# A change to a kernel

A Trainium2 kernel in Tile. Each change is traced through the code before it is run; then its result is given, and at the end why.

## The inputs

From the reference program:

~~~python
D_MODEL = 2048
BATCH = 1
SEQ = 256
DEPTH = 1
CHUNK = 64
Q_BLOCK = 128
N_MEM = 256
EPS = 1e-6
D_FF = 5504
MLA_HEADS = 8
QK_NOPE = 128
QK_ROPE = 64
V_HEAD = 128
Q_LORA = 512
KV_LORA = 256
ROPE_THETA = 10000.0
RWKV_HEADS = 16
RWKV_HEAD = 64
RWKV_WIDTH = RWKV_HEADS * RWKV_HEAD
DECAY_LORA = 64
A_LORA = 64
GATE_LORA = 128
LNX_EPS = 64e-5
MEM_HEADS = 4
MEM_HEAD = 256
N_BRANCH = 2
MLA_COLS = Q_LORA + KV_LORA + QK_ROPE
RWKV_COLS = 3 * RWKV_WIDTH + DECAY_LORA + A_LORA + GATE_LORA
GATE_COLS = N_BRANCH * D_MODEL
IN_COLS = MLA_COLS + RWKV_COLS + GATE_COLS
kernel_name = 'hybrid_mla_rwkv7_gated_macaron_layer'
~~~

The reference program's inputs, by name, type and shape:

~~~text
x: float32 [1, 256, 2048]
mem: float32 [1, 256, 2048]
positions: int32 [1, 256]
n_ffn1_pre: float32 [1, 2048]
n_ffn1_post: float32 [1, 2048]
w_ffn1_gate: float32 [1, 2048, 5504]
w_ffn1_up: float32 [1, 2048, 5504]
w_ffn1_down: float32 [1, 5504, 2048]
n_mix_pre: float32 [1, 2048]
n_mix_post: float32 [1, 2048]
w_in: float32 [1, 2048, 8256]
b_gate: float32 [1, 4096]
n_q_lat: float32 [1, 512]
w_uq: float32 [1, 512, 1536]
n_kv_lat: float32 [1, 256]
w_ukv: float32 [1, 256, 2048]
w_oa: float32 [1, 1024, 2048]
mu_shift: float32 [1, 3328]
w0: float32 [1, 1024]
w_w2: float32 [1, 64, 1024]
a0: float32 [1, 1024]
w_a2: float32 [1, 64, 1024]
w_g2: float32 [1, 128, 1024]
k_k: float32 [1, 1024]
k_a: float32 [1, 1024]
r_k: float32 [1, 16, 64]
lnx_w: float32 [1, 1024]
lnx_b: float32 [1, 1024]
w_ob: float32 [1, 1024, 2048]
w_o: float32 [1, 2048, 2048]
n_x_pre: float32 [1, 2048]
n_x_post: float32 [1, 2048]
n_mem: float32 [1, 2048]
w_cq: float32 [1, 2048, 1024]
w_ckv: float32 [1, 2048, 2048]
w_co: float32 [1, 1024, 2048]
n_ffn2_pre: float32 [1, 2048]
n_ffn2_post: float32 [1, 2048]
w_ffn2_gate: float32 [1, 2048, 5504]
w_ffn2_up: float32 [1, 2048, 5504]
w_ffn2_down: float32 [1, 5504, 2048]
~~~

## The kernel

This version passes the check below. Parts that the changes do not touch are left out, as marked.

~~~python
import math
from contextlib import ExitStack, contextmanager
import numpy as np
import concourse.bass as bass
import concourse.tile as tile
from concourse import mybir
from concourse.masks import make_identity
from concourse._compat import with_exitstack
F32 = mybir.dt.float32
F32R = mybir.dt.float32r
I32 = mybir.dt.int32
AF = mybir.ActivationFunctionType
# ... lines 13 to 15 left out
P = 128
D = 2048
T = 256
NT = T // P
KD = D // P
DFF = 5504
KF = DFF // P
# ... lines 23 to 27 left out
SKEW = 4
# ... lines 29 to 46 left out
NC = T // CHUNK
GP = 4
HEADS_G = 2 * GP
PAIRS = 2 * GP
# ... lines 51 to 56 left out
def _constants():
# ... lines 58 to 60 left out
    before = np.where(a[None, :] < 32, b[:, None] < a[None, :] % 32, b[:, None] <= a[None, :] % 32)
    out["gram"] = np.concatenate([before, np.roll(before, 32, axis=1)], axis=1).astype(np.float32)
# ... lines 63 to 68 left out
class Passage:
    def __init__(self, L, gain, spill=None):
        self.L, self.gain, self.spill = L, gain, spill
        self.wide = spill is not None
        self.h = L.hpool.tile([P, KD, 2, T], F32R, tag="hT", name="hT", bufs=1)
        flat = self.h.rearrange("p k a t -> p (k a t)")
        at = lambda i: flat[:, KD * T + i * WT : KD * T + (i + 1) * WT]
        self.slots = [(at(0), at(1)), (at(2), at(3))]
        self.ss = [L.stat.tile([P, 4], F32, tag="ss", name="ss") for _ in range(NT)]
        self.r, self.late = [], []
        self.row = L.lazy_row(lambda: self.r)
        self.parts = self.steps()
    def enter(self):
        self.manual = self.L.tc.manual_schedule(engines={mybir.EngineType.PE})
        self.manual.__enter__()
    def go(self, n):
        for _ in range(n):
            next(self.parts)
    def end(self):
        for _ in self.parts:
            pass
        self.manual.__exit__(None, None, None)
    def transposes(self, t, c, out):
        L = self.L
        s = slice(c * 512, (c + 1) * 512)
        self.moved = self.update(t, s)
        if c > 1:
            L.after(self.moved, self.tiled)
# ... lines 97 to 100 left out
    def squares(self, c, prev):
        L = self.L
        for t in range(NT):
            L.after(L.sumsq(L.X[:, t, c * 512 : (c + 1) * 512], self.ss[t][:, c : c + 1]), prev)
    def tile(self, t, c):
        L = self.L
        ts = slice(t * P, (t + 1) * P)
        pool, tag = (L.pst, "tr") if c == 0 else (L.pss, "sm")
        pts = [pool.tile([P, 2, P], F32, tag=tag, name="tr") for _ in range(2)]
        self.transposes(t, c, lambda j: pts[j % 2][:, j // 2, :])
        for j in range(4):
            k = 4 * c + j
            self.cast, self.tiled = L.split(
                pts[j % 2][:, j // 2, :], self.h[:, k, 0, ts], self.h[:, k, 1, ts], L.col(self.gain, k))
    def both(self, c):
        L = self.L
        pts = [L.pst.tile([P, 2, T], F32, tag="tr", name="tr") for _ in range(2)]
# ... lines 118 to 123 left out
    def steps(self):
# ... lines 125 to 134 left out
        if self.wide:
            self.tile(1, 1)
            for f in self.late:
                L.after(f(), self.moved)
# ... lines 139 to 148 left out
class Layer:
    def __init__(self, ctx, tc, a):
# ... lines 151 to 174 left out
        self.first = lambda: nc.scalar.activation(out=warm, in_=self.mhalf, func=AF.Copy, scale=self.mhalf)
# ... lines 176 to 178 left out
        for _ in range(SPIN):
# ... lines 180 to 193 left out
    def c(self, name, rows=P):
        o = 0
        for n, w in CST.items():
            if n == name:
                return self.cst[:rows, o : o + w]
# ... lines 199 to 217 left out
    def weave(self, hot, first, fill, second):
        at = {0: first, 1: second}
        def run(i, g):
            with self.priority(at[i]):
                v = next(g, None)
                at[i] = self.tc.cur_priority
            return v
        with self.tc.manual_schedule(engines={mybir.EngineType.PE}):
            owed = 0.0
            while (want := run(0, hot)) is not None:
                while (not want()) if callable(want) else owed < want:
                    got = run(1, fill)
                    if got is None:
                        break
                    owed += got
                owed = 0.0
            while run(1, fill) is not None:
                pass
    def after(self, ins, prev):
        same = ins.ins.engine == prev.ins.engine
        kind = mybir.DependencyClass.NoSync if same else mybir.DependencyClass.Sync
        self.tc.add_manual_dep(
            ins.ins, prev.ins.name, mybir.DependencyInfo(kind, mybir.DependencyReason.DATA), reason="order")
    def weights(self, w, nk, c0, n, feed=None, still=False, parts=False):
        nc = self.nc
        kt = WT // n
        for k in range(0, nk, kt):
            m = min(kt, nk - k)
            raw = self.wraw.tile([P, WT], F32, tag="wraw", name="wraw")
            if k in self.extra:
                hi, lo = self.extra.pop(k)
# ... lines 249 to 255 left out
            for j, stop in zip(cuts, cuts[1:]):
# ... lines 257 to 259 left out
                e = slice(j * n, (j + step) * n)
                early = feed is not None and k + j == 0
                load = (nc.scalar if early else nc.sync).dma_start(out=raw[:, e], in_=src[:, e])
                if parts and not early:
                    if feed is not None and k + j in (1, 2):
                        self.after(load, self.last_load)
# ... lines 266 to 268 left out
                with self.ahead(self.lead):
                    cast = self.last_cast = nc.scalar.copy(out=hi[:, e], in_=raw[:, e])
                    self.last_split = nc.vector.tensor_sub(
                        out=lo[:, e], in0=raw[:, e], in1=hi[:, e].bitcast(F32))
                prev = self.hold.pop(0) if self.hold else None
                if prev is not None:
                    self.after(cast, prev)
# ... lines 276 to 285 left out
    def lin_ch(self, *args):
        for _ in self.lin_ch_steps(*args):
            pass
    def lin_ch_steps(self, w, nk, c0, n, x, evac, feed=None, before=0, parts=False, spare=False):
# ... lines 290 to 292 left out
        ps = [pool.tile([P, 2, T], F32, tag=tag, name="mm") for _ in range(nt)]
        held = []
        def one(t, k, hi, lo):
            ts = slice(t * P, (t + 1) * P)
            for j in range(nt):
                s = slice(j * P, (j + 1) * P)
# ... lines 299 to 301 left out
        for k, hi, lo in self.weights(w, nk, c0, n, feed, True, parts):
            if k < before:
                held.append((k, hi, lo))
                one(0, k, hi, lo)
                yield k
                if k == before - 1:
# ... lines 308 to 311 left out
            for j in range(nt):
                s = slice(j * P, (j + 1) * P)
# ... lines 314 to 321 left out
        for j in range(nt):
            y = self.tmp.tile([P, T], F32, tag="half", name="half", bufs=2)
            low, tokens = self.plain(ps[j][:, 1, :], y)
            high, _ = self.plain(ps[j][:, 0, :], y)
            nc.scalar.copy(out=tokens, in_=low)
            nc.vector.tensor_add(tokens, tokens, high)
            evac(j, y)
    def lin_tok(self, *args):
        for _ in self.lin_tok_steps(*args):
            pass
    def lin_tok_steps(self, w, nk, c0, n, xh, xl, evac, skew=0, passage=None, before=0):
# ... lines 333 to 336 left out
        ps = [self.psm.tile([P, n], F32, tag="mm", name="mm") for _ in range(NT)]
# ... lines 338 to 345 left out
        for k, hi, lo in self.weights(w, nk, c0, n):
            if k < before:
                held.append((k, hi, lo))
                step(0, *held[-1])
                yield k
                if k == before - 1:
# ... lines 352 to 356 left out
            if k >= nk - skew:
                if passage is not None and not held:
                    passage.enter()
                held.append((k, hi, lo))
# ... lines 361 to 366 left out
        if passage is not None:
            evac(0, ps[0])
            held = [h for h in held if h[0] >= extra + 4] + [h for h in held if h[0] < extra + 4]
            for i, h in enumerate(held):
# ... lines 371 to 408 left out
    def lazy_row(self, r):
        made = []
        def get():
            if not made:
                made.append(self.row(r() if callable(r) else r))
# ... lines 414 to 419 left out
    def split(self, src, hi, lo, g=None):
# ... lines 421 to 423 left out
        return (
            nc.scalar.activation(out=hi, in_=src, func=AF.Copy, scale=g),
            nc.vector.scalar_tensor_tensor(
                out=lo, in0=src, scalar=g, in1=hi.bitcast(F32), op0=ALU.mult, op1=ALU.subtract))
    def transposed(self, src, hi, lo, gain, t, k0):
        nc = self.nc
        m = src.shape[-1] // P
        pt = self.pst.tile([P, m, P], F32, tag="tr", name="tr")
        for j in range(m):
            nc.tensor.transpose(pt[:, j, :], src[:, j * P : (j + 1) * P], self.ident)
        s = slice(t * P, (t + 1) * P)
        if isinstance(hi, list):
            self.split(pt, hi[t][:, k0 : k0 + m, :], lo[t][:, k0 : k0 + m, :])
            return
        if gain is None:
            self.split(pt, hi[:, k0 : k0 + m, s], lo[:, k0 : k0 + m, s])
            return
        for j in range(m):
            self.split(pt[:, j, :], hi[:, k0 + j, s], lo[:, k0 + j, s], self.col(gain, k0 + j))
    def pre_norm(self, gain, update):
        nc = self.nc
        h = self.hpool.tile([P, KD, 2, T], F32R, tag="hT", name="hT", bufs=1)
        hi, lo = h[:, :, 0, :], h[:, :, 1, :]
        ss = [self.stat.tile([P, 4], F32, tag="ss", name="ss") for _ in range(NT)]
        for c in range(4):
            s = slice(c * 512, (c + 1) * 512)
            pts = [self.pst.tile([P, 2, T], F32, tag="tr", name="tr") for _ in range(2)]
# ... lines 451 to 463 left out
    def pre_norm_input(self, srcT, gain, pool, squares, order=False):
        nc = self.nc
        h = pool.tile([P, KD, 2, T], F32R, tag="hT", name="hT", bufs=1)
# ... lines 467 to 472 left out
        def feed(k0, m):
# ... lines 474 to 477 left out
            if k0 and order:
                self.after(load, self.last_load)
            self.last_load = load
            while pending:
                pending.pop()()
# ... lines 483 to 485 left out
            if k0 + m == g + 4:
                pending.append(lambda x=self.xraw: square(g, x))
                if g == KD - 4:
                    pending.pop()()
# ... lines 490 to 505 left out
    def post_norm(self, lin, post, half, gain=None, spill=None):
        nc = self.nc
        y = self.hpool.tile([P, NT, D], F32, tag="big", name="y")
        ss = [self.stat.tile([P, 4], F32, tag="ss", name="ss") for _ in range(NT)]
        before = self.last_split
        r, late = {}, []
        passage = None
        def update(t, s, shared=False):
            x = self.X[:, t, s]
            if late and t == 1:
                late.pop()()
            if shared:
                nc.scalar.activation(out=y[:, t, s], in_=y[:, t, s], func=AF.Copy, scale=r[t])
# ... lines 519 to 522 left out
        for c in range(4):
# ... lines 524 to 527 left out
            s = slice(c * 512, (c + 1) * 512)
            self.after(nc.sync.dma_start(out=g, in_=post[:, s].partition_broadcast(P)), before)
            def evac(t, ps):
# ... lines 531 to 536 left out
                if passage is not None and passage.wide and t == 1:
                    passage.late.append(gained)
                elif passage is None and c == 3 and t == 1:
                    late.append(gained)
# ... lines 541 to 544 left out
    def ffn(self, normed, wg, wu, wd, post, *after):
        nc = self.nc
        passage = normed if isinstance(normed, Passage) else None
        h, row, *feed = (passage.h, passage.row) if passage else normed
        with self.tc.tile_pool(name="hid", bufs=1) as hid:
            mh = hid.tile([P, KF, T], F32R, tag="mh", name="mh")
            ml = hid.tile([P, KF, T], F32R, tag="ml", name="ml")
            def evacs(c0):
# ... lines 553 to 559 left out
                def ev_up(j, ps):
                    k = c0 // P + j
                    nc.vector.tensor_mul(gate[j], ps, gate[j])
                    self.split(gate[j], mh[:, k, :], ml[:, k, :])
                return ev_gate, ev_up
            for c0 in range(0, DFF, 256):
                n = min(256, DFF - c0)
                ev_gate, ev_up = evacs(c0)
                if c0 == 0 and passage is not None:
                    both = (self.lin_ch_steps(wg, KD, c0, n, h, ev_gate, before=4),
                            self.lin_ch_steps(wu, KD, c0, n, h, ev_up, before=4))
                    for steps in both:
                        for _ in zip(range(4), steps):
                            pass
                    passage.go(2)
                    for steps in both:
                        next(steps)
                    passage.end()
                    for k in range(4, KD + 4, 4):
                        for steps in both:
                            for _ in zip(range(4), steps):
                                pass
                    continue
                if c0 == 0:
                    third, ev_third = evacs(256)
                    both = (self.lin_ch_steps(wg, KD, 0, n, h, ev_gate, feed[0], parts=True),
                            self.lin_ch_steps(wu, KD, 0, n, h, ev_up, parts=True),
                            self.lin_ch_steps(wg, KD, 256, n, h, third, parts=True, spare=True))
                    for i, m in enumerate((1, 1, 2, 4, 4, 4)):
                        for steps in both:
                            if i == 5 and steps is both[2]:
                                feed[2]()
                            for _ in zip(range(m), steps):
                                pass
                    for steps in both:
                        for _ in steps:
                            pass
                    self.lin_ch(wu, KD, 256, n, h, ev_third)
# ... lines 598 to 603 left out
                self.lin_ch(wg, KD, c0, n, h, ev_gate)
                self.lin_ch(wu, KD, c0, n, h, ev_up)
            return self.post_norm(
                lambda c, ev, passage: self.lin_tok(
                    wd, KF, c * 512, 512, mh, ml, ev, (7 if passage else SKEW) * (c == 3), passage),
                post, True, *after)
    def rope_tables(self, tp):
# ... lines 611 to 614 left out
        self.after(nc.scalar.dma_start(out=self.inv, in_=self.a["inv"]), self.last_split)
        nc.scalar.dma_start(out=pi, in_=self.a["positions"])
        pf = tp.tile([P, NT], F32, name="pf")
        self.after(nc.vector.tensor_copy(out=pf, in_=pi), self.last_lo)
# ... lines 619 to 637 left out
    def rope(self, pool, x1, x2, o1, o2, t):
# ... lines 639 to 641 left out
        bc = lambda tb: tb[:, t, :].unsqueeze(1).broadcast_to(shape)
        cos, sin = bc(self.cos), bc(self.sin)
# ... lines 644 to 651 left out
    def latent_norm(self, pool, ps, r, n, hi, lo, gain, t):
# ... lines 653 to 659 left out
        nc.scalar.activation(out=cn[:, :n], in_=ps, func=AF.Copy, scale=q)
        self.transposed(cn[:, :n], hi, lo, gain, t, 0)
    def softmax(self, pool, sc, scale):
# ... lines 663 to 667 left out
        nc.vector.tensor_scalar_mul(mx, mx, -scale)
        p = pool.tile([P, 256], F32, tag="p", name="p", bufs=3)
        nc.scalar.activation(out=p[:, :n], in_=sc, func=AF.Exp, bias=mx, scale=scale, accum_out=sm)
# ... lines 671 to 673 left out
    def mla_latents(self, mp, pool, normed):
        nc, w_in = self.nc, self.a["w_in"]
        h, r = normed.h, normed.r
# ... lines 677 to 683 left out
        steps = self.lin_tok_steps(
            w_in, KD, 0, 512, h[:, :, 0], h[:, :, 1],
            lambda t, ps: self.latent_norm(mp, ps, r, 512, self.cqh, self.cql, "n_q_lat", t), before=BEFORE)
        for n in (5, BEFORE - 1, 2):
            for _ in zip(range(n), steps):
                pass
            normed.go(1)
        normed.end()
        self.rope_tables(pool)
        self.rw_columns(mp)
        for _ in steps:
            pass
        def ev(t, ps):
# ... lines 697 to 704 left out
            for j in range(2):
                q = slice(j * 64, j * 64 + 64)
                nc.scalar.copy(out=self.krT[q, j, t * P : (t + 1) * P], in_=pt[q])
        self.lin_tok(w_in, KD, 512, 320, h[:, :, 0], h[:, :, 1], ev)
    def mla_heads(self, pool):
# ... lines 710 to 714 left out
        for c in range(4):
            psk = [self.psm.tile([P, T], F32, tag="mm", name="mm") for _ in range(2)]
            psv = [self.psm.tile([P, T], F32, tag="mm", name="mm") for _ in range(2)]
            for k, hi, lo in self.weights(a["w_ukv"], 2, c * 512, 512):
# ... lines 719 to 722 left out
                for j in range(2):
                    s = slice(j * 256, j * 256 + P)
# ... lines 725 to 728 left out
                for t in range(NT):
                    s = slice(t * P, (t + 1) * P)
# ... lines 731 to 741 left out
        for c in range(4):
            def ev(t, ps):
# ... lines 744 to 752 left out
                s = slice(t * P, (t + 1) * P)
                nc.scalar.copy(out=self.qnT[:, 2 * c : 2 * c + 2, s], in_=pt[:, :2, :])
                nc.vector.tensor_copy(out=self.qrT[:, c, s], in_=pt[:, 2, :])
            self.lin_tok(a["w_uq"], 4, c * 384, 384, self.cqh, self.cql, ev)
    def mla_attend(self, pool):
# ... lines 758 to 762 left out
        scale = 192.0 ** -0.5
        for h in range(8):
            pt = self.pst.tile([P, 3, P], F32, tag="tr", name="tr")
            for qb in range(NT):
                n = (qb + 1) * P
                s = slice(qb * P, (qb + 1) * P)
# ... lines 769 to 773 left out
                p = self.softmax(pool, sc[:, :n], scale)
# ... lines 775 to 779 left out
            vs = slice(h * P, (h + 1) * P)
# ... lines 781 to 783 left out
    def rw_columns(self, pool):
# ... lines 785 to 792 left out
        ):
            so, n = COLS[src]
            self.after(nc.vector.tensor_scalar(
# ... lines 796 to 802 left out
    def shifted(self, pool, out, ps, row, mu, omu):
# ... lines 804 to 806 left out
        nc.scalar.activation(out=out, in_=x, func=AF.Copy, scale=omu)
        nc.vector.scalar_tensor_tensor(
            out=out[:, 1:], in0=x[:, : T - 1], scalar=mu, in1=out[:, 1:], op0=ALU.mult, op1=ALU.add)
    def rw_proj_rk(self, *args):
        for _ in self.rw_proj_rk_steps(*args):
            pass
        return self.rk
    def rw_proj_rk_steps(self, pool, normed, g, k=None, between=()):
        h, row = normed.h, normed.row
# ... lines 816 to 819 left out
        for dst, base, nm in ((k, 1856, "k"), (r, 832, "r")):
            if dst is r:
                yield from between
            for sl in range(2):
                def ev(j, ps):
                    p = 2 * sl + j
                    self.shifted(pool, dst[:, p, :], ps, row, self.col("mu_" + nm, g * GP + p), self.col2("omu_" + nm, g * GP + p))
                for _ in self.lin_ch_steps(w_in, KD, base + g * 512 + sl * 256, 256, h, ev):
                    yield 2 * CH_US
        self.rk = r, k
    def rw_proj_lora(self, pool, normed):
        h, row = normed.h, normed.row
# ... lines 832 to 834 left out
        def ev(j, ps):
# ... lines 836 to 840 left out
            else:
                nc.scalar.activation(out=dst, in_=dst, func=AF.Tanh, scale=0.5)
                nc.vector.tensor_scalar(out=dst, in0=dst, scalar1=0.5, scalar2=0.5, op0=ALU.mult, op1=ALU.add)
        self.lin_ch(self.a["w_in"], KD, 3904, 256, h, ev)
# ... lines 845 to 848 left out
    def rw_proj_v(self, mp, pool, normed):
        h, r = normed.h, normed.r
# ... lines 851 to 858 left out
        for c in range(2):
            s = slice(c * 512, (c + 1) * 512)
            mu = self.gp.tile([P, 512], F32, tag="g", name="g")
            nc.sync.dma_start(out=mu, in_=self.a["mu_v"][:, s].partition_broadcast(P))
            def ev(t, ps):
                cur = mp.tile([P, 512], F32, tag="hn", name="vc", bufs=2)
                prev = pool.tile([P, 512], F32, tag="vp", name="vp", bufs=2)
                nc.scalar.activation(out=cur, in_=ps, func=AF.Copy, scale=r[t])
                nc.gpsimd.dma_start(out=self.vraw[1 + t * P : 1 + (t + 1) * P, s], in_=cur)
                nc.gpsimd.dma_start(out=prev, in_=self.vraw[t * P : (t + 1) * P, s])
                def shift(t=t, s=s, mu=mu):
                    self.after(nc.vector.tensor_sub(prev, prev, cur), self.last_split)
                    nc.vector.tensor_mul(prev, prev, mu)
                    nc.vector.tensor_add(prev, prev, cur)
                    nc.gpsimd.dma_start(out=self.vsh[t * P : (t + 1) * P, s], in_=prev)
                self.later.append(shift)
            for k in self.lin_tok_steps(self.a["w_in"], KD, 2880 + c * 512, 512, h[:, :, 0], h[:, :, 1], ev):
                if k == 12:
                    self.do_later()
    def rw_alloc(self, pool):
        self.pad(pool, 384)
        self.ar = pool.tile([P, 2, NC, GP, 64], F32, tag="ar", name="ar")
        self.bk = pool.tile([P, 2, NC, GP, 64], F32, tag="bk", name="bk")
        self.wc = pool.tile([P, NC, PAIRS], F32, tag="wc", name="wc")
        self.osc = self.dram.tile([T, 1024], F32, name="osc")
    def rw_prep(self, pool, g, bon, ready):
# ... lines 885 to 895 stand in the diff
            for j in range(2):
                p = 2 * p2 + j
                for x in range(2):
                    q = slice(x * 64, (x + 1) * 64)
                    with self.hot():
                        nc.tensor.matmul(
                            pl[x][:, j, :], ww[q, p * P : (p + 1) * P], self.twa[q], start=True, stop=True)
            for j in range(2):
                p = 2 * p2 + j
                for x, (dst, bias) in enumerate(((lw, "hw0"), (ta, "ha0"))):
                    nc.scalar.activation(
                        out=dst[:, p, :], in_=pl[x][:, j, :], func=AF.Tanh,
                        bias=self.col2(bias, g * GP + p), scale=0.5)
        scan = pool.tile([P, NC, CHUNK], F32, tag="ww", name="scan", bufs=2)
        nc.gpsimd.memset(scan, 1.0)
        nc.gpsimd.memset(scan[:, :, 0:1], 0.0)
        scan = scan.rearrange("q c s -> q (c s)")
        yield ready
        r, k = self.rk
        for p in range(GP):
            nc.scalar.activation(out=kk[:, p, :], in_=k[:, p, :], func=AF.Copy, scale=self.col("k_k", g * GP + p))
# ... lines 917 to 921 left out
        sq = p4("sq")
        nc.scalar.activation(out=sq, in_=kk, func=AF.Square)
# ... lines 924 to 926 left out
        for t in range(NT):
            for p in range(GP):
                with self.hot():
                    nc.tensor.matmul(
                        ssp[:, t, :], sq[:, p, t * P : (t + 1) * P], sel[:, p, :],
# ... lines 932 to 936 left out
        x = pool.tile([P, NT, GP, P], F32, tag="p4", name="bych", bufs=6)
# ... lines 938 to 943 left out
        for p2 in range(GP // 2):
# ... lines 945 to 950 left out
            behind(nc.vector.scalar_tensor_tensor(
                out=kk[:, 2 * p2 : 2 * p2 + 2, :], in0=kk[:, 2 * p2 : 2 * p2 + 2, :], scalar=-1.0, in1=ps,
                op0=ALU.mult, op1=ALU.mult))
        kf, rk = p4("kf"), p4("rk")
        for p in range(GP):
            pg = g * GP + p
            nc.scalar.activation(
                out=kf[:, p, :], in_=ta[:, p, :], func=AF.Identity, scale=self.col2("hka", pg),
                bias=self.col2("omhka", pg))
        nc.scalar.activation(out=ta, in_=ta, func=AF.Copy, scale=-0.5, bias=-0.5)
        for p in range(GP):
            nc.scalar.activation(
                out=rk[:, p, :], in_=r[:, p, :], func=AF.Copy, scale=self.col("r_k", g * GP + p))
        yield 2.6
        behind(nc.vector.tensor_mul(k, k, kf))
        yield 2.6
        behind(nc.vector.tensor_mul(ta, ta, kk))
        yield 2.6
        behind(nc.vector.tensor_mul(rk, rk, k))
        yield 5.2
        for t in range(NT):
            pb = self.pss.tile([P, HEADS_G], F32, tag="sm", name="pb")
            for p in range(GP):
                with self.hot():
                    nc.tensor.matmul(
                        pb, rk[:, p, t * P : (t + 1) * P], sel[:, p, :], start=(p == 0), stop=(p == GP - 1))
# ... lines 977 to 982 stand in the diff
        nc.gpsimd.memset(e1[:, :, :, 0:1], 1.0)
        nc.scalar.activation(out=e1[:, :, :, 1:], in_=v4(lw), func=AF.Exp)
        nc.scalar.activation(out=e2, in_=lw, func=AF.Exp, scale=-1.0)
        arv = self.ar[:, g].rearrange("q c p (x s) -> q p c x s", x=2)
        bkv = self.bk[:, g].rearrange("q c p (x s) -> q p c x s", x=2)
        for out, x, y in (
            (bkv[:, :, :, g, :], v4(ta), v4(e2)), (bkv[:, :, :, 1 - g, :], v4(k), v4(e2)),
            (arv[:, :, :, g, :], v4(kk), e1[:, :, :, 0:CHUNK]), (arv[:, :, :, 1 - g, :], v4(r), e1[:, :, :, 1:]),
        ):
            behind(nc.vector.tensor_mul(out, x, y))
            yield 2.6
        nc.vector.tensor_copy(
            out=self.wc[:, :, g * GP : (g + 1) * GP].rearrange("q c p -> q p c"), in_=e1[:, :, :, CHUNK])
    def half(self, i):
        return slice(64 * i, 64 * i + 64)
    def role(self, i, x, g):
        o = 64 * i + 32 * (x ^ g)
        return slice(o, o + 32)
    def rw_gram(self, G):
# ... lines 1002 to 1006 left out
        for cc in range(NC // 2):
            ps, pt = tiles(self.pss, "sm", "gr"), tiles(self.pst, "tr", "bt")
            for e, p, g, h in units:
                q = self.half(h)
                nc.tensor.matmul(
                    ps[g][self.half(h ^ g), e, p, :], self.bk[q, g, 2 * cc + e, p, :],
                    self.ar[q, g, 2 * cc + e, p, :], start=True, stop=True)
            for e, p, g, h in units:
                q = self.half(h)
                nc.tensor.matmul(
                    pt[g][self.half(h ^ g), e, p, :], self.bk[q, g, 2 * cc + e, p, :], self.ident[q, q],
                    start=True, stop=True)
            for g in range(2):
# ... lines 1020 to 1022 left out
                nc.scalar.copy(out=self.bk[:, g, 2 * cc : 2 * cc + 2], in_=pt[g])
            yield 2.6
    def rw_inverse(self, pool, G):
# ... lines 1026 to 1028 left out
        LT = pool.tile([2 * nb, C, C], F32, tag="p4", name="LT", bufs=6)
        TT = pool.tile([2 * nb, C, C], F32, tag="p4", name="TT", bufs=6)
        tm = pool.tile([2 * nb, C, C], F32, tag="p4", name="tm", bufs=6)
# ... lines 1032 to 1055 left out
    def rw_values(self, pool, c):
        uv = pool.tile([P, PAIRS, 64], F32, tag="uv", name="uv", bufs=3)
        for g in range(2):
            for i in range(2):
# ... lines 1060 to 1063 left out
                if c < 3:
                    self.after(load, self.small)
        return uv
    def rw_chain(self, pool, G):
        nc = self.nc
        units = [(j, g, h) for j in range(GP) for g in range(2) for h in range(2)]
        block = lambda rows, c, j, g, cols: G[rows, g, c // 2, c % 2, j, cols]
        role, half = self.role, self.half
        ones = lambda g: slice(GP * g, GP * g + GP)
# ... lines 1073 to 1075 left out
        self.last_o = []
        copies = (nc.scalar.copy, nc.vector.tensor_copy)
        def from_values(c, uv):
            po = both(self.pss, "sm", "po")
            for j, g, h in units:
                rows = role(h ^ g, 1, g)
                nc.tensor.matmul(
                    po[g][half(h ^ g), j, :], block(rows, c, j, g, slice(0, 64)), uv[rows, GP * g + j, :],
# ... lines 1084 to 1088 left out
        for c in range(NC):
            uv = uvs[c]
            if c + 2 < NC:
                uvs.append(self.rw_values(pool, c + 2))
            if S is not None:
                for j, g, h in units:
                    rows = half(h)
                    nc.tensor.matmul(
                        po[g][half(h ^ g), j, :], self.ar[rows, g, c, j, :], S[rows, GP * g + j, :], start=False,
                        stop=(j == GP - 1))
            rhs = pool.tile([P, PAIRS, 64], F32, tag="ww", name="rhs", bufs=2)
            for g, copy in enumerate(copies):
# ... lines 1101 to 1104 left out
            for j, g, h in units:
                rows = role(h ^ g, 0, g)
                nc.tensor.matmul(
                    pu[rows, GP * g + j, :], block(rows, c, j, g, role(0, 0, g)), rhs[rows, GP * g + j, :],
                    start=True, stop=True)
            for g, copy in enumerate(copies):
                for i in range(2):
                    rows = role(i, 0, g)
                    solved = copy(out=uv[rows, ones(g)], in_=pu[rows, ones(g)])
                    if c == 0:
                        self.after(solved, (self.last_cast, self.last_split)[g])
            if c == NC - 1:
                self.last_S = solved
            yield 2.2
            if c < NC - 1:
                pn = both(self.pst, "tr", "pn")
                for j, g, h in units:
                    rows = half(h ^ g)
                    nc.tensor.matmul(
                        pn[g][half(h), j, :], self.bk[rows, g, c, j, :], uv[rows, GP * g + j, :],
# ... lines 1125 to 1130 left out
                else:
                    for g in range(2):
                        nc.vector.tensor_add(Sn[:, ones(g)], S[:, ones(g)], pn[g])
                    self.last_S = nc.vector.tensor_mul(Sn, Sn, w)
            for j, g, h in units:
                rows = role(h ^ g, 0, g)
                nc.tensor.matmul(
                    po[g][role(h ^ g, 1, g), j, :], block(rows, c, j, g, role(0, 1, g)), uv[rows, GP * g + j, :],
# ... lines 1139 to 1144 left out
                    a = i * 512 + g * 256
                    last = nc.gpsimd.dma_start(
                        out=self.osc[c * CHUNK : (c + 1) * CHUNK, a : a + 256],
                        in_=o[role(i, 1, g), ones(g)].rearrange("q p v -> q (p v)"))
            self.last_o.append(last)
            if c < NC - 1:
                S = Sn
                yield 1.4
                po = from_values(c + 1, uvs[c + 1])
    def rw_scale(self, pool, t, h, bon, behind):
        nc, a = self.nc, self.a
        cs = slice(h * 512, (h + 1) * 512)
        ts = slice(t * P, (t + 1) * P)
        H = HEADS_G
        rows = pool.tile([P, 2, 512], F32, tag="p4", name="lnx", bufs=6)
        for j, n in enumerate(("lnx_w", "lnx_b")):
            self.after(nc.gpsimd.dma_start(out=rows[:, j, :], in_=a[n][:, cs].partition_broadcast(P)), behind)
        ab = pool.tile([P, 2, 512], F32, tag="p4", name="ab", bufs=6)
        self.after(nc.gpsimd.dma_start(out=ab[:, 1, :], in_=self.vsh[ts, cs]), behind)
        def arithmetic():
# ... lines 1165 to 1175 stand in the diff
    def rw_group_norm(self, pool, t, ab):
        nc = self.nc
        H = HEADS_G
        ovs = []
        for h in range(2):
            ov = pool.tile([P, 2, 512], F32, tag="p4", name="ov", bufs=6)
            nc.gpsimd.dma_start(out=ov[:, 0, :], in_=self.osc[t * P : (t + 1) * P, h * 512 : (h + 1) * 512])
            ovs.append(ov)
        heads = lambda ov, j: ov[:, j, :].rearrange("p (h v) -> p h v", v=64)
        bc = lambda x: x.unsqueeze(2).broadcast_to([P, H, 64])
# ... lines 1186 to 1213 stand in the diff
    def gate_steps(self, pool, normed, c, use):
        nc = self.nc
        h, r = normed.h, normed.r
        b = self.gp.tile([P, 512], F32, tag="g", name="g")
        nc.sync.dma_start(out=b, in_=self.a["b_gate"][:, c * 512 : (c + 1) * 512].partition_broadcast(P))
        def ev(t, ps):
            x = pool.tile([P, 512], F32, tag="hn", name="gt", bufs=2)
            nc.vector.scalar_tensor_tensor(out=x, in0=ps, scalar=r[t], in1=b, op0=ALU.mult, op1=ALU.add)
            nc.scalar.activation(out=x, in_=x, func=AF.Tanh, scale=0.5)
            use(t, x)
        for _ in self.lin_tok_steps(self.a["w_in"], KD, 4160 + c * 512, 512, h[:, :, 0], h[:, :, 1], ev):
            yield TOK_US
    def out_a(self, *args):
        for _ in self.out_a_steps(*args):
            pass
    def out_a_steps(self, ya, blocks=range(4)):
        for c in blocks:
            s = slice(c * 512, (c + 1) * 512)
            for _ in self.lin_tok_steps(
# ... lines 1233 to 1235 left out
    def mix(self, normed, xsp):
# ... lines 1237 to 1239 left out
        with tc.tile_pool(name="mixp", bufs=1) as mp:
# ... lines 1241 to 1243 left out
            with tc.tile_pool(name="mla", bufs=1) as pool:
                self.mla_latents(mp, pool, normed)
                self.rw_proj_lora(mp, normed)
                self.rw_proj_v(mp, pool, normed)
# ... lines 1248 to 1250 left out
                rk = self.rw_proj_rk(mp, normed, 0)
            with tc.tile_pool(name="rwkv", bufs=1) as pool:
                bon = mp.tile([P, NT, 2 * PAIRS], F32, name="bon")
# ... lines 1254 to 1256 left out
                zh, zl, found = [], [], set()
                def z_tiles(where, *tags):
                    for x, tag in zip((zh, zl), tags):
                        x.append(where.tile([P, 8, P], F32R, tag=tag, name="z"))
                def fill():
                    k = self.ar[:, 1].rearrange("q c p x -> q (c p x)")[:, : GP * T].rearrange("q (p t) -> q p t", p=GP)
                    yield from self.rw_proj_rk_steps(mp, normed, 1, k, self.out_a_steps(ya, range(1)))
# ... lines 1264 to 1266 left out
                    for c in range(8):
                        s = slice(c % 4 * 512, (c % 4 + 1) * 512)
                        def use0(t, x):
                            nc.vector.scalar_tensor_tensor(
                                out=ya[:, t, s], in0=x, scalar=1.0, in1=ya[:, t, s], op0=ALU.add, op1=ALU.mult)
                        def use1(t, x):
                            nc.gpsimd.dma_start(out=t1d[t * P : (t + 1) * P, s], in_=x)
                        yield from self.gate_steps(mp, normed, c, use0 if c < 4 else use1)
                def rwkv():
                    yield from self.rw_prep(pool, 0, bon, 0.0)
                    yield from self.rw_prep(pool, 1, bon, lambda: "rk" in found)
                    yield lambda: "ya" in found
                    yield 2.0
                    G = self.hpool.tile([P, 2, NC // 2, 2, GP, 64], F32, tag="big", name="G")
                    tc.cur_priority = base
                    yield from self.rw_gram(G)
                    self.rw_inverse(pool, G)
                    E2, ab, scale, norm = E, {}, {}, {}
                    def low(f, *args):
                        nonlocal E2
                        with self.priority(E2):
# ... lines 1288 to 1330 stand in the diff
                self.lead = LEAD
# ... lines 1332 to 1337 stand in the diff
                        t1 = pool.tile([P, 2, 512], F32, tag="p4", name="t1", bufs=6)
                        nc.gpsimd.dma_start(out=t1[:, 0, :], in_=t1d[t * P : (t + 1) * P, s])
                        m = t1[:, 1, :]
                        nc.vector.scalar_tensor_tensor(
# ... lines 1342 to 1358 stand in the diff
    def xattn(self, m, xsp):
        nc, a, tc = self.nc, self.a, self.tc
        with tc.tile_pool(name="xat", bufs=1) as pool:
            squares = pool.tile([P, 2, 8, T], F32, tag="oT", name="squares")
            squares = squares.rearrange("p a k t -> p (a k) t")
            mem, feed = self.pre_norm_input(a["memT"], "n_mem", pool, squares)
            mr, mrow = self.square_stats(squares)
            todo = [lambda k=k: feed(k, 4) for k in range(0, KD, 4)] + [mr, int, mrow]
            update = self.mix_out(*m, xsp, lambda: todo and todo.pop(0)())
            kT = pool.tile([P, 8, T], F32, name="kT")
            v = pool.tile([P, NT, 1024], F32, name="xv")
            def kv(h):
                self.lin_ch(a["w_ckv"], KD, h * 512, 256, mem,
                            lambda j, ps: nc.vector.tensor_mul(kT[:, 2 * h + j, :], ps, mrow()))
                self.lin_tok(a["w_ckv"], KD, h * 512 + 256, 256, mem[:, :, 0], mem[:, :, 1],
                             lambda t, ps: nc.scalar.activation(
                                 out=v[:, t, h * 256 : (h + 1) * 256], in_=ps, func=AF.Copy, scale=mr()[t]))
            for h in range(2):
                kv(h)
            base = tc.cur_priority
            with self.priority(base + 1000):
                for h in range(2, 3):
                    kv(h)
                after = tc.cur_priority
            hq, _, row = self.pre_norm("n_x_pre", update)
            tc.cur_priority = after
            o = pool.tile([P, 2, 8, T], F32R, tag="oT", name="oT")
            def query(h):
                q = pool.tile([P, 2, T], F32, tag="q", name="q", bufs=4)
                self.lin_ch(a["w_cq"], KD, h * 256, 256, hq,
                            lambda j, ps: nc.vector.tensor_mul(q[:, j, :], ps, row()))
                return q
            def attend(h, q):
# ... lines 1392 to 1402 left out
                for j in range(2):
                    po = self.pss.tile([P, T], F32, tag="sm", name="xo")
                    for m in range(NT):
                        vs = slice(h * 256 + j * P, h * 256 + (j + 1) * P)
# ... lines 1407 to 1410 left out
            qs.append(query(2))
            attend(1, qs[1])
            qs.append(query(3))
# ... lines 1414 to 1416 left out
            return self.post_norm(
                lambda c, ev, passage: self.lin_tok(
                    a["w_co"], 8, c * 512, 512, o[:, 0], o[:, 1], ev, 8 * (c == 3), passage),
                a["n_x_post"], False, "n_ffn2_pre")
    def store(self, update):
        for t in range(NT):
            for c in range(4):
                s = slice(c * 512, (c + 1) * 512)
# ... lines 1425 to 1427 left out
def layer(ctx: ExitStack, tc, a):
    L = Layer(ctx, tc, a)
    def load(i):
        t, s = i // 2, slice(i % 2 * 1024, (i % 2 + 1) * 1024)
        L.after(tc.nc.sync.dma_start(out=L.X[:, t, s], in_=a["x"][t * P : (t + 1) * P, s]), L.last_split)
    squares = L.hpool.tile([P, KD, T], F32, tag="big", name="squares")
    h, feed = L.pre_norm_input(a["xT"], "n_ffn1_pre", L.hpool, squares, True)
    stats, row = L.square_stats(squares)
    normed = (h, row, feed, load, stats)
    xsp = L.dram.tile([T, D], F32, name="xsp")
    passage = L.ffn(normed, a["w_ffn1_gate"], a["w_ffn1_up"], a["w_ffn1_down"], a["n_ffn1_post"], "n_mix_pre", xsp)
    passage = L.xattn(L.mix(passage, xsp), xsp)
    L.store(L.ffn(passage, a["w_ffn2_gate"], a["w_ffn2_up"], a["w_ffn2_down"], a["n_ffn2_post"]))
_WEIGHTS = (
    "w_ffn1_gate", "w_ffn1_up", "w_ffn1_down", "w_in", "w_uq", "w_ukv", "w_oa", "w_w2", "w_a2", "w_g2", "w_ob",
    "w_o", "w_cq", "w_ckv", "w_co", "w_ffn2_gate", "w_ffn2_up", "w_ffn2_down",
)
_CUTS = {
    "w_ffn1_gate": 256, "w_ffn1_up": 256, "w_ffn1_down": 512, "w_uq": 384, "w_ukv": 512, "w_oa": 512, "w_ob": 512,
    "w_in": [512, 320] + [256] * 8 + [512] * 2 + [256] + [512] * 8,
    "w_o": 512, "w_cq": 256, "w_ckv": 256, "w_co": 512, "w_ffn2_gate": 256, "w_ffn2_up": 256, "w_ffn2_down": 512,
# ... lines 1449 to 1451 left out
def _tiles(w, cuts, moving):
# ... lines 1453 to 1455 left out
    for i, n in enumerate(cuts):
        kt = WT // n
        order = np.arange(n).reshape(-1, 2).T.reshape(-1) if moving(i, n) else np.arange(n)
        for k in range(0, nk, kt):
            out.append(w[k * P : (k + kt) * P, c0 + order].reshape(-1, P, n).transpose(1, 0, 2).reshape(-1))
# ... lines 1461 to 1463 left out
def _layout(inputs):
    f = lambda n: np.ascontiguousarray(np.asarray(inputs[n]))
    arr = {"x": f("x")[0], "mem": f("mem")[0], "positions": f("positions")[0].reshape(NT, P).T}
    for n in ("x", "mem"):
        arr[n + "T"] = arr[n].T.reshape(KD, P, T).transpose(1, 0, 2)
# ... lines 1469 to 1477 left out
    arr["w_ob"] = arr["w_ob"][heads]
    for n in ("w_g2", "lnx_w", "lnx_b"):
# ... lines 1480 to 1483 left out
    for n in COLS:
        v = {"mu_r": mu[:1024], "mu_k": mu[1024:2048], "mu_wa": mu[3072:3200], "mu_g": mu[3200:3328]}.get(n)
        v = f(n)[0].reshape(-1) if v is None else v
        cols.append(v.reshape(-1, P).T)
# ... lines 1488 to 1504 left out
~~~

## The check

Each version is built for the chip and then run in the instruction-level simulator with its race detector on. The run must end, and the outputs must be finite and agree with the reference within bounds. A version can fail by a data race, a semaphore race, a deadlock, NaN or inf, wrong values, a read of memory that it has not written, or a refusal by the build. The simulator fills memory that was never written with NaN and refuses most reads of bytes that still belong to an earlier tile. Tile gives a tile its slot at its first write; tiles of one tag take their slots in the order in which the code first writes them, while other ready work may be reordered; a deadlock over slots is found when the kernel is built.

## Change 1, to the kernel above

~~~diff
--- before.py
+++ after.py
@@ -885,11 +885,17 @@
         nc, a = self.nc, self.a
         p4 = lambda nm: pool.tile([P, GP, T], F32, tag="p4", name=nm, bufs=6)
         behind = lambda ins: self.after(ins, self.last_split)
-        ww = pool.tile([P, 512], F32, tag="ww", name="ww", bufs=2)
-        cs = slice(g * 512, (g + 1) * 512)
-        nc.gpsimd.dma_start(out=ww[:64], in_=a["w_w2"][:, cs])
-        self.small = nc.gpsimd.dma_start(out=ww[64:], in_=a["w_a2"][:, cs])
-        yield 8.0
+        def small(g):
+            ww = pool.tile([P, 512], F32, tag="ww", name="ww", bufs=2)
+            cs = slice(g * 512, (g + 1) * 512)
+            nc.gpsimd.dma_start(out=ww[:64], in_=a["w_w2"][:, cs])
+            self.small = nc.gpsimd.dma_start(out=ww[64:], in_=a["w_a2"][:, cs])
+            return ww
+        if g == 0:
+            ww = small(0)
+            yield 8.0
+        else:
+            ww = self.ww
         lw, ta, kk = p4("lw"), p4("ta"), p4("kk")
         for p2 in range(GP // 2):
             pl = (self.pss.tile([P, 2, T], F32, tag="sm", name="lora"), self.pst.tile([P, 2, T], F32, tag="tr", name="lora"))
@@ -977,6 +983,8 @@
             for h in range(2):
                 o = (h ^ g) * PAIRS + GP * g
                 nc.vector.tensor_copy(out=bon[:, t, o : o + GP], in_=pb[:, h * GP : (h + 1) * GP])
+        if g == 0:
+            self.ww = small(1)
         e1 = pool.tile([P, GP, NC, CHUNK + 1], F32, tag="e1", name="e1")
         e2 = p4("e2")
         v4 = lambda x: x.rearrange("q p (c s) -> q p c s", s=CHUNK)
@@ -1165,11 +1173,12 @@
             v = ab[:, 1, :].rearrange("p (h v) -> p h v", v=64)
             scaled = nc.vector.tensor_mul(
                 v, v, bon[:, t, h * H : (h + 1) * H].unsqueeze(2).broadcast_to([P, H, 64]))
-            self.after(scaled, self.last_S)
+            self.after(scaled, self.last_split if t == 0 else self.last_S)
             nc.vector.tensor_add(ab[:, 1, :], ab[:, 1, :], rows[:, 1, :])
+            yield ab
             pg = self.psm.tile([P, 512], F32, tag="mm", name="pg")
             nc.tensor.matmul(pg, self.sg[:, ts], self.wg2[:, cs], start=True, stop=True)
-            self.after(nc.vector.tensor_mul(ab[:, 0, :], rows[:, 0, :], pg), self.last_S)
+            self.after(nc.vector.tensor_mul(ab[:, 0, :], rows[:, 0, :], pg), self.last_split)
             nc.vector.tensor_mul(ab[:, 1, :], ab[:, 1, :], pg)
             yield ab
         return arithmetic()
@@ -1186,28 +1195,25 @@
         yield
         var, self.normed = [], []
         for ov in ovs:
-            behind = self.last_S if t == 0 else self.last_split
+            behind = self.last_split
             o, sq = heads(ov, 0), heads(ov, 1)
             mean = self.stat.tile([P, H], F32, tag="gm", name="gm")
             var.append(self.stat.tile([P, H], F32, tag="gv", name="gv"))
             self.after(nc.vector.tensor_reduce(out=mean, in_=o, axis=AX.X, op=ALU.add), behind)
             nc.vector.tensor_scalar_mul(mean, mean, 1.0 / 64)
             nc.vector.tensor_sub(o, o, bc(mean))
-            if t:
-                yield
-                self.after(nc.vector.tensor_mul(sq, o, o), self.last_split)
-            else:
-                nc.vector.tensor_mul(sq, o, o)
+            yield
+            self.after(nc.vector.tensor_mul(sq, o, o), self.last_split)
             nc.vector.tensor_reduce(out=var[-1], in_=sq, axis=AX.X, op=ALU.add)
             nc.vector.tensor_scalar(
                 out=var[-1], in0=var[-1], scalar1=1.0 / 64, scalar2=LNX_EPS, op0=ALU.mult, op1=ALU.add)
             nc.gpsimd.tensor_tensor(out=var[-1], in0=var[-1], in1=self.mhalf.broadcast_to([P, H]), op=ALU.pow)
             yield
         for h, ov in enumerate(ovs):
-            behind = self.last_S if t == 0 else self.last_split
             o = heads(ov, 0)
-            self.after(nc.vector.tensor_mul(o, o, bc(var[h])), behind)
-            nc.vector.tensor_mul(ov[:, 0, :], ov[:, 0, :], ab[t, h][:, 0, :])
+            self.after(nc.vector.tensor_mul(o, o, bc(var[h])), self.last_split)
+            yield
+            self.after(nc.vector.tensor_mul(ov[:, 0, :], ov[:, 0, :], ab[t, h][:, 0, :]), self.last_split)
             nc.vector.tensor_add(ov[:, 0, :], ov[:, 0, :], ab[t, h][:, 1, :])
             self.normed.append(ov[:, 0, :])
             yield
@@ -1288,43 +1294,44 @@
                             v = f(*args)
                             E2 = tc.cur_priority
                         return v
-                    def behind_chunk(n):
-                        if n == 1:
-                            self.wg2 = pool.tile([P, 1024], F32, tag="p4", name="wg2", bufs=6)
-                            self.after(nc.gpsimd.dma_start(out=self.wg2, in_=a["w_g2"]), self.last_o[0])
-                        if n in (1, 7):
-                            for h in range(2):
-                                scale[n // 7, h] = self.rw_scale(pool, n // 7, h, bon, self.last_o[n - 1])
-                        if n == 3:
-                            for h in range(2):
-                                ab[0, h] = next(scale[0, h])
-                        if n == 4:
-                            norm[0] = self.rw_group_norm(pool, 0, ab)
-                        if n in (4, 5, 6):
-                            for _ in range(1 + (n > 4)):
-                                next(norm[0])
-                        if n == 7:
+                    def load_wg2():
+                        self.wg2 = pool.tile([P, 1024], F32, tag="p4", name="wg2", bufs=6)
+                        self.after(nc.gpsimd.dma_start(out=self.wg2, in_=a["w_g2"]), self.last_o[0])
+                    def scales(t, h):
+                        scale[t, h] = self.rw_scale(pool, t, h, bon, self.last_o[-1])
+                    def scaled(t, h):
+                        ab[t, h] = next(scale[t, h])
+                    def norms(t):
+                        norm[t] = self.rw_group_norm(pool, t, ab)
+                        next(norm[t])
+                    def z_first(t, h):
+                        if t == h == 0:
                             z_tiles(mp, "r", "k")
-                            for h in range(2):
-                                self.transposed(self.normed[h], zh, zl, None, 0, 4 * h)
-                    seen = 0
+                        self.transposed(self.normed[h], zh, zl, None, t, 4 * h)
+                    tasks = [(1, load_wg2), (1, scales, 0, 0), (1, scales, 0, 1)]
+                    tasks += [(3, scaled, 0, h) for h in (0, 0, 1, 1)] + [(4, norms, 0)]
+                    tasks += [(5, lambda: next(norm[0]))] * 4 + [(6, lambda: next(norm[0]))] * 4
+                    tasks += [(7, z_first, 0, 0), (7, z_first, 0, 1), (7, scales, 1, 0), (7, scales, 1, 1)]
+                    def do():
+                        _, f, *args = tasks.pop(0)
+                        low(f, *args)
                     for want in self.rw_chain(pool, G):
-                        if len(self.last_o) > seen:
-                            seen = len(self.last_o)
-                            low(behind_chunk, seen)
                         yield want
+                        if tasks and len(self.last_o) >= tasks[0][0]:
+                            do()
+                    while tasks:
+                        do()
                     tc.cur_priority = E2
-                    norm[1] = self.rw_group_norm(pool, 1, ab)
-                    next(norm[1])
+                    norms(1)
+                    for h in (0, 0, 1, 1):
+                        scaled(1, h)
+                        yield 2.6
+                    for us in (2.6, 2.6, 2.6, 2.6, 1.9, 1.9, 1.9, 3.0):
+                        next(norm[1])
+                        yield us
+                    z_tiles(pool, "ar", "bk")
                     for h in range(2):
-                        ab[1, h] = next(scale[1, h])
-                    for us in (10.0, 2.6, 2.6, 2.6, 2.6, 2.6):
-                        yield us
-                        next(norm[1])
-                    z_tiles(pool, "ar", "bk")
-                    yield 3.0
-                    for h in range(2):
-                        self.transposed(self.normed[h], zh, zl, None, 1, 4 * h)
+                        z_first(1, h)
                         yield 3.0 - h
                 self.lead = FIRST
                 self.weave(rwkv(), C, fill(), B)
@@ -1332,6 +1339,7 @@
                 tc.cur_priority = E + 20000
                 m2 = self.hpool.tile([P, KD, 2, T], F32R, tag="hT", name="mT", bufs=1)
                 mh, ml = m2[:, :, 0], m2[:, :, 1]
+                self.merged = []
                 for c in range(4):
                     s = slice(c * 512, (c + 1) * 512)
                     def ev(t, ps):
@@ -1342,17 +1350,29 @@
                             out=m, in0=t1[:, 0, :], scalar=1.0, in1=ps, op0=ALU.add, op1=ALU.mult)
                         nc.vector.tensor_add(m, m, ya[:, t, s])
                         nc.vector.tensor_scalar_mul(m, m, 0.5)
-                        self.transposed(m, mh, ml, None, t, 4 * c)
-                    for _ in self.lin_tok_steps(a["w_ob"], 8, c * 512, 512, zh, zl, ev, before=4 * (c == 0)):
-                        pass
+                        self.merged.append(lambda: self.transposed(m, mh, ml, None, t, 4 * c))
+                    with tc.manual_schedule(engines={mybir.EngineType.PE}):
+                        for i, _ in enumerate(
+                                self.lin_tok_steps(a["w_ob"], 8, c * 512, 512, zh, zl, ev, before=4 * (c == 0))):
+                            self.turn_merged(i)
         return mh, ml
+    def turn_merged(self, i):
+        if i in (5, 8) and self.merged:
+            self.merged.pop(0)()
     def mix_out(self, mh, ml, xsp, filling):
         nc, a = self.nc, self.a
         self.X = self.hpool.tile([P, NT, D], F32, tag="big", name="X")
         for t in range(NT):
             self.after(nc.sync.dma_start(out=self.X[:, t, :], in_=xsp[t * P : (t + 1) * P, :]), self.last_mm)
         def lin(c, ev, _):
-            for i, _ in enumerate(self.lin_tok_steps(a["w_o"], KD, c * 512, 512, mh, ml, ev, SKEW * (c == 3))):
+            steps = enumerate(self.lin_tok_steps(a["w_o"], KD, c * 512, 512, mh, ml, ev, SKEW * (c == 3)))
+            if c == 0:
+                with self.tc.manual_schedule(engines={mybir.EngineType.PE}):
+                    for i, _ in steps:
+                        self.turn_merged(i)
+                        if i == 8:
+                            break
+            for i, _ in steps:
                 if c and i % 8 == 0:
                     filling()
         return self.post_norm(lin, a["n_mix_post"], False)
~~~

### Trace

1. The hunks in order.
 - `rw_prep` start: `small(g)` allocates `ww` (tag "ww", bufs=2) and issues two Pool DMAs; g==1 uses `self.ww`.
 - `rw_prep` later: `if g == 0: self.ww = small(1)`, placed before `e1`.
 - `rw_scale`: anchors change, and a `yield ab` is added after the bias add.
 - `rw_group_norm`: anchors become `self.last_split`, and yields become unconditional.
 - `rwkv`: `behind_chunk` becomes a task list driven by `len(self.last_o)`. The t=1 tail is rewritten.
 - `mix`: `self.merged = []`. The transposes of `m` into `mh`/`ml` (tag "hT") become deferred lambdas run by `turn_merged(i)`, with PE in manual order.
 - `mix_out`: for c==0 the first steps run under a manual PE schedule and pop further lambdas.

2. `ww`: does g==1 read a weight tile that exists? `rw_prep(pool, 0, ...)` is exhausted by `yield from` before `rw_prep(pool, 1, ...)` begins, and its printed path runs `self.ww = small(1)`. Inside `small`, `cs` uses the parameter g, so the columns are 512:1024. Rows :64 and 64: are both written, so all 128 partitions are covered. The matmuls read `ww[q, p * P : (p + 1) * P]`, q being each half. That access is covered.

3. "ww" slots: the write order is ww(0), scan(0), ww(1), scan(1), then the `rhs` tiles. With two slots, ww(1) needs ww(0) free; its last readers are the lora matmuls of g=0, traced earlier. scan(1) needs scan(0) free. The scan readers are among left-out lines, but `lw` is finished by the time `e1` takes its Exp, so they lie in g=0. Rhs of chunk 0 needs ww(1) free, whose readers are the g=1 lora matmuls. No wait points forward.

4. Generator counts. `rw_scale.arithmetic` now has two yields. The tasks hold `(3, scaled, 0, h) for h in (0, 0, 1, 1)`, two nexts each; the t=1 tail uses the same (0, 0, 1, 1). `rw_group_norm`: one yield after the loads, then two per `ov` in the variance loop (4) and two per `ov` in the last loop (4), 9 in all. `norms(0)` takes one and the two groups of four take eight. For t=1, `norms(1)` takes one and the tuple of eight `us` takes eight. The last `normed.append` precedes the ninth yield, so `self.normed` holds two entries. No StopIteration arises.

5. Is `self.normed` of t=0 replaced before use? It is reset after the first yield of norm[1], in the eight-step loop, after `while tasks: do()` has drained both `z_first(0, h)`. `z_tiles(mp, "r", "k")` runs once at t==h==0, and `z_tiles(pool, "ar", "bk")` before `z_first(1, 0)`, so `zh[1]` exists. Closed.

6. Does `rw_group_norm` for t=1 need `ab[1, h]` too early? `norms(1)` runs only to the first yield; `ab[t, h]` is read in the last loop, after the four `scaled(1, h)` calls. For t=0, `ab[0, h]` is filled at length 3, and task order is the list order. Closed.

7. "p4" slots (6) in that order: wg2, lnx(0,0), ab(0,0), lnx(0,1), ab(0,1), ov0, ov1. The seventh, ov1, needs a slot such as lnx(0,0)'s, released by its second next at the length-3 tasks, which come earlier. At t=1, wg2, two lnx, two ab and one ov fill six; the second ov waits for the release of an older tile. That release comes from Vector and PE work on lnx(1,0), which does not depend on the ov DMAs. No cycle is seen.

8. Anchors: `self.last_split` replaces `self.last_S` in several places. Both name already traced instructions on the same engine, so only NoSync order edges result; data edges stay Tile's. `scales` uses `self.last_o[-1]`, nonempty since the first task needs length 1. Closed.

9. `mix`, the deferred transpose: `self.merged.append(lambda: self.transposed(m, mh, ml, None, t, 4 * c))`. Which values do `m`, `t` and `c` have when the lambda runs? `m` and `t` are locals of one call of `ev(t, ps)`, so each lambda keeps its own. `c` is not a parameter of `ev`; it is the variable of `for c in range(4)` in `mix`, shared by every lambda and read at the call. Previously `transposed` ran inside `ev`, during its own block.

10. First trip, c=0: the list starts empty. The evacuation of a block follows its accumulation over nk=8, so lambdas for t=0 and t=1 are appended at the block's end and i==5 finds nothing. Block c=1: at i==5 the list is nonempty, and `self.merged.pop(0)()` runs a block-0 lambda while `c` is 1. `transposed` gets k0 = 4, so block-0 columns land in `mh[:, 4:8, s]`. Block 0 belonged in `mh[:, 0:4, s]`.

11. Could a pop fall inside the block's own loop? The yields at the end of `lin_tok_steps` are in left-out lines. If a yield with i==8 follows an evacuation, it can take at most one of the two lambdas, since i==5 lies before the evacuation. The other is left for a later block and sees a larger `c`. If eight yields are all there are for c>=1, i==8 never occurs and only one lambda is taken per block, so some never run. In every reading at least one token half of block 0 is turned with c>=1.

12. Middle and last trips, two pops per block: block 1 goes to k 8..11 (c=2), and block 2 to 12..15 (c=3). Block 3's two run in `mix_out`, where `mix` has returned with c==3, so they also go to 12..15, the right place. Block 2 is overwritten. No instruction writes `mh[:, 0:4, :]` or `ml[:, 0:4, :]`.

13. Who reads them? `lin` in `mix_out` runs `lin_tok_steps(a["w_o"], KD, c * 512, 512, mh, ml, ev, ...)` over k = 0..15, so k=0 is read at the first step of c==0. `m2` is a fresh tile with tag "hT", bufs=1, whose slot was held by `normed.h`. Those bytes were never written through `m2` and still belong to the earlier tile. The simulator refuses such a read.

14. A second place: block 3's lambdas run in `mix_out`, and `m` is part of `t1` from `pool` "rwkv", which `mix` has already closed. The xat pool is then open and may hold the same bytes. How the builder treats an access after the pool's exit is not printed, and the Trainium skill does not say. This remains a lesser concern.

15. `mix_out`, c==0: `steps` is one enumerate, broken at i==8 and continued by the second loop, so no index is lost. The transposes for k0=12 are traced by i==8, ahead of k=12. That part closes.

16. Weighing: the late-bound `c` is certain on every schedule and leaves k=0..3 of `m2` unwritten for at least one token half. Finite wrong values would need those bytes to pass as valid, which the ownership check prevents. A refusal over the closed pool is possible but rests on unseen behaviour. The forecast is a read of memory that `m2` never wrote, met at the first `w_o` matmuls.

Verdict before the run: it reads memory that it has not written, or goes out of bounds (chance of passing: 4 in 100).

### Result

The version read memory that it had not written, or went out of bounds.

~~~text
RuntimeError: Attempt to read data for sbuf tensor mT_11152 (id: 911) accessed memory that's potentially conflicting with
  - hT_5366 (line 73, id: 401)
~~~

## Trying a fix

Steps 9 to 13 found it: `mT_11152` is `m2`, `hT_5366` (line 73) the `Passage` tile before it. The repair must bind each block's `c` and turn all eight halves; step 11 left it open whether `i==8` comes in a block in time for both halves, so index 7 replaces it.

~~~diff
--- before.py
+++ after.py
@@ -1351,5 +1351,5 @@
                         nc.vector.tensor_add(m, m, ya[:, t, s])
                         nc.vector.tensor_scalar_mul(m, m, 0.5)
-                        self.merged.append(lambda: self.transposed(m, mh, ml, None, t, 4 * c))
+                        self.merged.append(lambda c=c: self.transposed(m, mh, ml, None, t, 4 * c))
                     with tc.manual_schedule(engines={mybir.EngineType.PE}):
                         for i, _ in enumerate(
@@ -1358,5 +1358,5 @@
         return mh, ml
     def turn_merged(self, i):
-        if i in (5, 8) and self.merged:
+        if i in (5, 7) and self.merged:
             self.merged.pop(0)()
     def mix_out(self, mh, ml, xsp, filling):
~~~

Each block's two halves are turned at indices 5 and 7 of the next block, into their own four columns; block 3's pair is turned in `mix_out` before k=12. All of `m2` is then written before its reads. The remaining risk is step 14: block 3's `m` is read after its pool has closed. The failing version built with such reads, which favours acceptance, but its run may have stopped before them. Chance of passing: 68 in 100.

The patched version passed the check.

The run confirms that both edits together pass the check; the patched version was not run on a chip. Binding `c` removes the late binding, and the deferral stays, with block 3's pair still turned in `mix_out`. Moving the second turn from index 8 to 7 rests on a guess at left-out yields of `lin_tok_steps`; if index 8 never came in blocks 1 to 3, one turn a block would leave halves unturned even with `c` bound.

## Why change 1 failed

Python reads a free variable of a lambda when the lambda runs: `m` and `t` are locals of one `ev` call, but `c` is the loop variable of `mix`. Before the change `transposed` ran inside `ev`, within its own block, so `c` was still right; once deferred, at least one token half of block 0 missed its columns `mh[:, 0:4]` and `ml[:, 0:4]`. That an unwritten tile may as a rule not be read through its slot comes from the stated check.

On a chip the matmuls would take stale bytes for those columns, and later blocks would overwrite each other's columns, so results would be wrong; this follows from the code, not run.

The trace in hindsight. Steps 9 to 11 and 13 decided it.

Step 12's exact k ranges assume two pops per block, which rests on the left-out yields of `lin_tok_steps`; step 11 covers the other readings. Step 3 relied on left-out readers of `scan`.

The runs agree with the late binding; halves never turned could give the same message. The read doubted in step 14, block 3's `m` read after pool "rwkv" has closed, also stands in the patched version, whose `lambda c=c:` still runs in `mix_out`; the check accepted it there, which settles nothing about a chip.

To carry over. When a call made inside a loop is deferred into a lambda, check each free name it uses, since all are read when the lambda runs: a local of the one call that made the lambda keeps its value if nothing rebinds it, but a loop variable of any enclosing function may have moved on, and slices indexed by it move. A default such as `c=c` fixes the value when the lambda is made.
